# A change to a kernel

A Trainium2 kernel in raw Bass. Each change is traced through the code before it is run; then its result is given, and at the end why.

## The inputs

From the reference program:

~~~python
D_MODEL = 1024
BATCH = 1
SEQ = 256
DEPTH = 1
RET_HEADS = 4
RET_QK_DIM = 128
RET_V_DIM = 256
RET_CHUNK = 128
RET_QK_W = RET_HEADS * RET_QK_DIM
RET_V_W = RET_HEADS * RET_V_DIM
NA_HEADS = 8
NA_HEAD_DIM = 64
NA_W = NA_HEADS * NA_HEAD_DIM
GRID_W = 64
NA_WIN_ROWS = 8
NA_WIN_COLS = 16
NA_Q_BLOCK_COLS = 16
NA_K_BLOCK_COLS = 32
NA_REL_ROWS = 2 * NA_WIN_ROWS - 1
NA_REL_COLS = 2 * NA_WIN_COLS - 1
D_FF = 2816
RMS_EPS = 1e-6
ROPE_BASE = 10000.0
NEG_INF = -1e30
MIX_SPLITS = (RET_QK_W, RET_QK_W, RET_V_W, RET_V_W, NA_W, NA_W, NA_W, D_MODEL, D_MODEL)
MIX_IN_W = sum(MIX_SPLITS)
DEPTH_2 = 2
N_MIXERS = 2
N_MOBA_LAYERS = (DEPTH_2 + 1) // 2
N_DIFF_LAYERS = DEPTH_2 // 2
MOBA_HEAD_DIM = 64
MOBA_HEADS = D_MODEL // MOBA_HEAD_DIM
MOBA_BLOCK = 256
MOBA_TOPK = 3
MOBA_Q_CHUNK = 16
DIFF_HEAD_DIM = 64
DIFF_HEADS = D_MODEL // (2 * DIFF_HEAD_DIM)
DIFF_Q_BLOCK = 128
D_FF_2 = 4 * D_MODEL
ROPE_THETA = 500000.0
MOBA_ROT = MOBA_HEAD_DIM // 4
LN_EPS = 1e-5
def setup_inputs(seed=0):
    out = dict(first_inputs(seed))
    for name, value in second_inputs(seed + 1).items():
        if name != "x":
            out[name + "_2"] = value
    return out
def setup_inputs(seed=0):
    import zlib
    import numpy as np
    out = dict(_drawn_inputs(seed))
    spreads = {}
    factors = {'na_rel_bias': 8.0,
     'ffn2_post_norm': 3.357,
     'diff_lam_q1_2': 5.783,
     'diff_lam_k1_2': 4.168,
     'diff_lam_k2_2': 3.695,
     'diff_subln_g_2': 8.0}
    for name, (base, spread) in spreads.items():
        noise = np.random.default_rng([zlib.crc32(name.encode()), seed]).standard_normal(out[name].shape)
        drawn = base * np.exp(spread * noise) if base else spread * noise
        out[name] = __import__('jax').numpy.asarray(drawn.astype(out[name].dtype))
    for name, factor in factors.items():
        out[name] = (out[name] * factor).astype(out[name].dtype)
    return out
~~~

## The kernel

This version passes the check below. Parts that the changes do not touch are left out, as marked.

~~~python
from contextlib import ExitStack
import math
import numpy as np
import concourse.bass as bass
from concourse import mybir
ALU = mybir.AluOpType
ACT = mybir.ActivationFunctionType
AX = mybir.AxisListType
F32 = mybir.dt.float32
F32R = mybir.dt.float32r
U32 = mybir.dt.uint32
I32 = mybir.dt.int32
P = 128
SEQ = 256
NT = SEQ // P
D = 1024
KD = D // P
BANK = 512
D_FF = 2816
FF_B = 256
N_FF = D_FF // FF_B
D_MLP = 4096
MLP_B = 512
N_MLP = D_MLP // MLP_B
# ... lines 25 to 27 left out
UNIT = 2048
# ... lines 29 to 32 left out
NA_H, NA_D = 8, 64
# ... lines 34 to 38 left out
HD = 64
# ... lines 40 to 47 left out
N_MIX = len(MIX_BLOCKS)
QKV_BLOCKS = [("q", 0), ("k", 0), ("v", 0), ("q", 1), ("k", 1), ("v", 1)]
# ... lines 50 to 53 left out
U_MOBA = U_FFN2 + 3 * N_FF
U_MLP1 = U_MOBA + 2 * len(QKV_BLOCKS) + 4
U_DIFF = U_MLP1 + 4 * N_MLP
U_MLP2 = U_DIFF + 2 * len(QKV_BLOCKS) + 4
# ... lines 58 to 62 left out
PB_MIX, PB_MOBA = 0, N_MIX
PB_DIFF = N_MIX + len(QKV_BLOCKS)
S_FFN1, S_MIX, S_FFN2, S_MOBA, S_MLP1, S_DIFF, S_MLP2 = range(7)
LAST_UNIT = {S_FFN1: U_MIX - 1, S_MIX: U_FFN2 - 1, S_FFN2: U_MOBA - 1, S_MOBA: U_MLP1 - 1, S_MLP1: U_DIFF - 1,
             S_DIFF: U_MLP2 - 1, S_MLP2: N_UNITS - 1}
CH_NA, CH_RET, CH_MERGED, CH_MOBA_O, CH_DIFF_O = 0, 4, 12, 20, 28
RMS_STAGES, LN_STAGES = (S_FFN1, S_MIX, S_FFN2), (S_MOBA, S_MLP1, S_DIFF)
BY_UNIT = (S_MIX, S_MOBA, S_DIFF)
LATE = (S_MLP1, S_MLP2)
ROOTED = (S_MOBA, S_MLP1, S_DIFF, S_MLP2)
PARTS_BEFORE = {S_FFN1: 0, S_MIX: 3, S_FFN2: 5, S_MOBA: 8, S_MLP1: 10, S_DIFF: 13, S_MLP2: 15}
OUT_BANK = {S_FFN1: 0, S_MIX: 4, S_FFN2: 0, S_MOBA: 4, S_MLP1: 0, S_DIFF: 4, S_MLP2: 0}
# ... lines 75 to 86 left out
def by_pairs(b, t, h):
    return h == 0 and (1 <= b and t == 0 or b == S_DIFF)
def pair_no(b, t):
    return b + (b > S_DIFF) + t
# ... lines 91 to 117 left out
        self.sem, self.n = sem, 0
# ... lines 119 to 123 left out
def two_blocks_kernel(nc, d, out):
    with ExitStack() as ctx:
        def sb(name, shape, dt=F32):
            return ctx.enter_context(nc.sbuf_tensor(name, shape, dt))
        def sem(name):
            return ctx.enter_context(nc.semaphore(name))
# ... lines 130 to 165 left out
        rstd = sb("rstd", [P, NT])
        sq_x = sb("sq_x", [P, NT])
        rstd_x = sb("rstd_x", [P, NT])
        newton = sb("newton", [P, 4, 4 * NT])
        moments = sb("moments", [P, NT, 2])
        head_sq = sb("head_sq", [P, 4, NT])
        head_rstd = sb("head_rstd", [P, 4 * NT])
        head_eps = sb("head_eps", [P, 4, NT])
        head_root = sb("head_root", [P, 2, 2 * NT])
        shift = sb("shift", [P, NT])
        top = sb("top", [P, 2, 2, NT])
        total = sb("total", [P, 4, 4])
        inv = sb("inv", [P, 4])
# ... lines 179 to 184 stand in the diff
            return ps[:, b * BANK:(b + n) * BANK]
        def part(off, n, t=None):
            v = area[:, off:off + n]
            return v if t is None else v.rearrange("p (t n) -> p t n", t=t)
# ... lines 189 to 201 stand in the diff
        stage = [part(7168, 1024, NT), part(8192, 1024, NT)]
        bias = [part(10240, 512, NT), part(10752, 512, NT)]
        scr = [part(11264 + 512 * i, 512) for i in range(5)]
        ret_probs, decays = scr[0:2], scr[2:4]
        decay_tmp = scr[4]
        na_scores, na_probs, na_probsT = scr[0], scr[1:3], scr[3:5]
        q2T = [part(0, 1024, 4), part(1024, 1024, 4)]
        k2T = [part(2048, 1024, 4), part(3072, 1024, 4)]
        v2 = part(4096, 2048, NT)
        stage2 = [part(6144, 1024, NT), part(7168, 1024, NT)]
        o2 = part(8192, 2048, NT)
        probs = [part(10240, 768), part(11008, 768)]
        moba_probsT = part(11776, 768)
        probs_w, diff_probsT = part(11776, 384), part(12160, 384)
        rope2_t = [part(12544 + 128 * i, 128, NT) for i in range(4)]
        causal = part(13056, 3 * P)
        rot2 = part(13440, 4 * 8 * ROT).rearrange("p (c t n) -> p c t n", c=2, t=NT)
        vec_rows, later_rows, adab_rows = area[0:32, 0:P], area[0:64, 4608:4608 + P], area[0:96, 4608 + P:4608 + 2 * P]
        rel = area[0:REL_USED * NA_H, 11264 - P:11264]
# ... lines 221 to 225 left out
        turned_lo, turned_sum, turned_sq = part(0, 512, 2), part(512, 512, 2), part(1024, 512, 2)
# ... lines 227 to 229 left out
        row_ffn = part(12288, D)
        lam_in, lam_prod = part(4096, 4 * HD, 4), part(4096 + 4 * HD, HD)
        ada_mlp = part(4096, 2 * UNIT)
        squares_of = aux[:, 3584:4096].rearrange("p (t n) -> p t n", t=NT)
        quarter_f32 = [aux[:, 3072:3584], aux[:, 3584:4096]]
        sq_dump = part(0, 4 * BANK, 4)
# ... lines 236 to 242 left out
        sq_done = sem("sq_done")
        shift_done = sem("shift_done")
        x_quarter, z_quarter = sem("x_quarter"), sem("z_quarter")
        xT_done, xT_out, xT_lo_done = sem("xT_done"), sem("xT_out"), sem("xT_lo_done")
        var_done, root_done = sem("var_done"), sem("root_done")
        xT_pair, xT_lo_pair = sem("xT_pair"), sem("xT_lo_pair")
        z_half, xT_half = sem("z_half"), sem("xT_half")
        third_part_taken = sem("third_part_taken")
        xT_hi_pair, xT_hi_done = sem("xT_hi_pair"), sem("xT_hi_done")
        norm_in, norm_root = sem("norm_in"), sem("norm_root")
        chunksT = sem("chunksT")
        ch_act, ch_lo = sem("ch_act"), sem("ch_lo")
        x_new = sem("x_new")
# ... lines 256 to 261 stand in the diff
        vec_step, pool_step = sem("vec_step"), sem("pool_step")
        ld_ident, ld_x = sem("ld_ident"), [[sem(f"ld_x{t}{h}") for h in range(2)] for t in range(NT)]
        table_zero, still_zero = sem("table_zero"), sem("still_zero")
        first_landed, first_hi, first_lo = sem("first_landed"), sem("first_hi"), sem("first_lo")
        first_x, first_x_hi = sem("first_x"), sem("first_x_hi")
        ld_gain = sem("ld_gain")
        ld_vec, ld_vec2, ld_const, ld_row, ld_tab = sem("ld_vec"), sem("ld_vec2"), sem("ld_const"), sem("ld_row"), sem("ld_tab")
        vecT, vec_out, c_done = sem("vecT"), sem("vec_out"), sem("c_done")
        small_exp, small_in = sem("small_exp"), sem("small_in")
        exponent_done, decay_done = sem("exponent_done"), sem("decay_done")
        ret_s, ret_p, ret_y, ret_sq, ret_out = (sem("ret_" + n) for n in ("scores", "probs", "sums", "squares", "out"))
        gate_rg, gated, half_merged, merged = sem("gate_rg"), sem("gated"), sem("half_merged"), sem("merged")
        rel_zero, rel_in, rel_out, bias_in = (sem(n) for n in ("rel_zero", "rel_in", "rel_out", "bias_in"))
# ... lines 275 to 293 left out
        def out_part(s, t, n):
            return bank(OUT_BANK[s] + 2 * t + n)
# ... lines 296 to 302 left out
        def _(sp):
# ... lines 304 to 404 left out
            qkv_out(U_MOBA, d["moba_w_in_2"][0], d["moba_w_out_2"][0])
            mlp(U_MLP1, 0)
            qkv_out(U_DIFF, d["diff_w_in_2"][0], d["diff_w_out_2"][0])
# ... lines 408 to 423 left out
        def _(pe):
# ... lines 425 to 430 left out
            def in_unit(u, lhs, c0, banks, first, last, ch=None, part=False, tiles=range(NT), middle=None):
# ... lines 432 to 434 left out
                for t in tiles:
                    for k in range(4):
# ... lines 437 to 441 left out
                        mm = three(bank(banks[t]), lhs[0][:, c, tile(t)], lhs[1][:, c, tile(t)], rhi[:, k, :],
# ... lines 443 to 445 left out
                    elif part:
                        mm.then_inc(part_done, 1)
            def down_part(u, h, c0, t, n, first, last):
                rhi = hi_w[:, ring_slot(u), :].rearrange("p (k n) -> p k n", k=2)
                rlo = lo_w[:, ring_slot(u), :].rearrange("p (k n) -> p k n", k=2)
                for k in range(2):
                    mm = three(bank(2 * t + n), h[0][:, h[2] + c0 + k, tile(t)], h[1][:, h[2] + c0 + k, tile(t)],
# ... lines 453 to 486 left out
            def x_quarter_T(b, t, h, src):
# ... lines 488 to 491 left out
                else:
                    pe.wait_ge(z_quarter, quarter(b - 1 - S_MOBA, t, h))
# ... lines 494 to 497 left out
            def entry_unit(u, b, t, block, half, between=None):
# ... lines 499 to 505 left out
                for k in range(4):
# ... lines 507 to 510 left out
                    mm = three(bank(4 + 2 * block + t), xT_hi[:, 4 * half + k, tile(t)], xT_lo[:, 4 * half + k, tile(t)],
# ... lines 512 to 514 left out
            def late_T(b, pair):
                if pair == 0:
                    pe.wait_ge(z_half, LATE.index(b) + 1)
                else:
                    pe.wait_ge(z_quarter, quarter(b - 1 - S_MOBA, 0, 0))
# ... lines 520 to 525 left out
            def by_high(u, t, k):
                c, rhi = 4 * u + k, opening_parts(u)[0]
                pe.matmul(bank(4 + t), xT_hi[:, c, tile(t)], rhi[:, k, :], start=c == 0, stop=False)
                pe.matmul(bank(4 + t), xT_lo[:, c, tile(t)], rhi[:, k, :], start=False, stop=False)
            def by_low(u, t, k):
                c, rlo = 4 * u + k, opening_parts(u)[1]
                return pe.matmul(bank(4 + t), xT_hi[:, c, tile(t)], rlo[:, k, :], start=False, stop=c == KD - 1)
# ... lines 533 to 589 left out
            def late_entry(u0, b):
# ... lines 591 to 593 left out
                def x_high(u, block, half, t, ks, parts=(0, 1)):
                    for k in ks:
                        for part in parts:
                            mm = pe.matmul(bank(4 + 2 * block + t), xT_hi[:, 4 * half + k, tile(t)], weights(u)[part][:, k, :],
                                           start=half == 0 and k == 0 and part == 0, stop=False)
                    return mm
                def x_low(u, block, half, t, ks):
                    for k in ks:
                        mm = pe.matmul(bank(4 + 2 * block + t), xT_lo[:, 4 * half + k, tile(t)], weights(u)[0][:, k, :],
# ... lines 603 to 640 left out
            def transposes(src, col0, n, off0):
                for c in range(n):
                    for t in range(NT):
                        off = off0 + c * SEQ + t * P
                        mm = pe.transpose(ps[:, off:off + P], src[:, t, col0 + c * P:col0 + (c + 1) * P], ident[:, :])
                return mm
# ... lines 647 to 659 left out
            def later_vectors_T():
                pe.wait_ge(ld_vec2, VEC_LOADS_2)
                off = 2 * BANK
                pe.transpose(ps[:, off:off + 64], later_rows[0:64, 0:P], ident[0:64, 0:64])
                pe.transpose(ps[:, off + P:off + P + 96], adab_rows[:, :], ident[0:96, 0:96]).then_inc(vecT, 1)
# ... lines 665 to 694 left out
            def mlp(s, u0, b0, t0):
                def up_turned(j):
# ... lines 697 to 704 left out
                    for f in range(2):
                        dst, cols = bank(pair + f), slice(f * P, (f + 1) * P)
# ... lines 707 to 736 left out
            def proj(u0, pb, b, half, tiles=range(NT)):
                if b >= 2 and half == 0 and 0 in tiles:
                    pe.wait_ge(proj_out, pb + b - 1)
# ... lines 740 to 746 left out
            idle_products(3)
            pe.wait_ge(ld_ident, 16)
            x_quarter_T(0, 0, 0, x)
            pe.wait_ge(ld_gain, 16)
            pe.transpose(ps[:, 2 * BANK:2 * BANK + KD], vec_rows[0:KD, :], ident[0:KD, 0:KD]).then_inc(vecT, 1)
            idle_products(3)
            first_unit()
            pe.wait_ge(ld_vec, VEC_LOADS)
            pe.transpose(ps[:, 3 * BANK:3 * BANK + 32], vec_rows[0:32, :], ident[0:32, 0:32]).then_inc(vecT, 1)
            second_unit()
            for t in range(NT):
                entry_unit(U_FFN1 + 2, 0, t, 1, 0)
# ... lines 759 to 776 stand in the diff
                    for m in range(NT):
                        off = (2 + h % 2) * BANK + t * RET_DV
                        mm = pe.matmul(ps[:, off:off + RET_DV],
                                       ret_probs[h % 2][:, m * SEQ + t * P:m * SEQ + (t + 1) * P],
# ... lines 781 to 787 stand in the diff
                for e in range(2):
# ... lines 789 to 795 stand in the diff
                pe.wait_ge(na_shares, h + 1)
                pe.wait_ge(ret_out, RET_H)
                if h >= 1:
                    pe.wait_ge(at_p, h)
                for m in range(NT):
                    for t in range(NT):
                        off = 2 * BANK + m * SEQ + t * P
                        src = na_probs[h % 2][:, t * SEQ + m * P:t * SEQ + (m + 1) * P]
                        mm = pe.transpose(ps[:, off:off + P], src, ident[:, :])
                mm.then_inc(at_t, 1)
            def na_outputs_of(pair):
                pe.wait_ge(at_p, 2 * pair + 2)
                pe.wait_ge(proj_out, PB_MIX + 7)
                pe.wait_ge(ch_lo, CH_NA + pair)
                for m in range(NT):
                    for e in range(2):
                        h = 2 * pair + e
                        mm = pe.matmul(ps[NA_D * e:NA_D * e + NA_D, 3 * BANK:3 * BANK + SEQ], nv[:, m, h * NA_D:(h + 1) * NA_D],
                                       na_probsT[e][:, m * SEQ:(m + 1) * SEQ], start=m == 0, stop=m == NT - 1)
                mm.then_inc(at_o, 2)
            for b in range(N_MIX):
                for half in range(2):
# ... lines 818 to 833 stand in the diff
                        ret_scores(slot - 8)
                    if 0 <= slot - 18 < NA_H and slot % 2 == 0:
                        na_outputs_of(slot // 2 - 9)
                    if 0 <= slot - 16 < NA_H:
                        na_weights_T(slot - 16)
                    if 0 <= slot - 14 < NA_H and slot % 2 == 0:
                        na_scores_of(slot // 2 - 7)
            pe.wait_ge(gated, 2)
            pe.wait_ge(at_p, NA_H)
            pe.wait_ge(ch_lo, CH_NA + 4)
            chunks_of(y_nat, 0, KD, 0)
            u = U_MIX + 2 * N_MIX
            for n in range(2):
                pe.wait_ge(proj_out, PB_MIX + N_MIX - 1 + n)
# ... lines 848 to 855 left out
            in_unit(u + 5, xT, 4, [2, 3], False, True)
            pe.wait_ge(half_merged, 2)
            pe.wait_ge(ch_lo, CH_MERGED + 4)
            in_unit(u + 6, hT, 0, [4, 6], True, False)
            pe.wait_ge(merged, 2)
            chunks_of(g_ret, BANK, 4, 0)
            for t in range(NT):
                in_unit(u + 7, hT, 0, [5, 7], True, False, tiles=[t])
                in_unit(u + 8, xT, 4, [4, 6], False, True, CH_MERGED, part=True, tiles=[t])
                if t == 1:
                    for h in range(2):
                        x_quarter_T(S_FFN2, 0, h, x)
                in_unit(u + 9, xT, 4, [5, 7], False, True, CH_MERGED, part=True, tiles=[t])
# ... lines 869 to 875 stand in the diff
                        pe.wait_ge(at_m, ab + 4)
                    transposes(stage2[n % 2], 0, 4, 0).then_inc(headT, 1)
                def scores(c):
                    half, j = c // 4, c % 4
                    pe.wait_ge(headT_out, hb + 2 * half + 2)
                    pe.wait_ge(at_m, ab + c)
                    for e in range(2):
                        row = slice(HD * e, HD * e + HD)
                        pe.matmul(ps[:, e * BANK:e * BANK + P], q2T[half][row, j, 0:P], k2T[half][row, j, 0:P],
                                  start=True, stop=True)
                        mm = pe.matmul(ps[:, e * BANK + P:e * BANK + 3 * P], q2T[half][row, j, P:SEQ],
                                       k2T[half][row, j, :], start=True, stop=True)
                    mm.then_inc(at_s, 1)
# ... lines 889 to 906 left out
                def outputs(c):
                    pe.wait_ge(at_p, ab + c + 1)
                    outputs_taken(c)
                    pe.wait_ge(proj_out, pb + 3 * (c // 4) + 3)
# ... lines 911 to 927 left out
                def outputs_T(pair):
                    pe.wait_ge(at_out, 2 * pair + 2)
                    pe.wait_ge(at_norm, NORMED[pair])
                    if pair < 2:
                        pe.wait_ge(proj_out, pb + 5)
# ... lines 933 to 942 left out
                def last_chunks(n, t, ks):
# ... lines 944 to 946 left out
                    for k in ks:
                        if t == 0:
                            pe.wait_ge(ch_lo, ch_o + 4 + k + 1)
                        mm = three(bank(4 + n + 2 * t), xT_hi[:, 4 + k, tile(t)], xT_lo[:, 4 + k, tile(t)],
# ... lines 951 to 957 left out
                for slot, between, events in DIFF_SLOTS if diff else MOBA_SLOTS:
                    if 3 <= slot < 14:
                        for t in range(NT):
                            if slot < 12:
                                proj(u0, pb, slot // 2, slot % 2, tiles=[t])
                            else:
# ... lines 964 to 966 left out
                                if slot == 12 and (t == 1 or not diff):
                                    pe.wait_ge(proj_out, pb + 5 + t)
# ... lines 969 to 976 left out
                            last_chunks(n, 0, range(4)).then_inc(part_done, 1)
                        last_chunks(0, 1, range(4)).then_inc(w_used, 1)
                        last_chunks(1, 1, (0, 1, 2))
                        late_T(s + 1, 0)
                        last_chunks(1, 1, (3,)).then_inc(w_used, 1)
                        late_T(s + 1, 1)
                    for event in events:
                        do[event[0]](int(event[1:]))
                    if slot == 3:
                        if not diff:
                            modulation_rows()
                        else:
# ... lines 989 to 997 stand in the diff
            def split_hi(u):
                if u >= N_UNITS:
                    return
                act.wait_ge(w_landed[ring_slot(u)], landed(u))
                act.activation(hi_w[:, ring_slot(u), :], w_raw[:, ring_slot(u), :], ACT.Copy).then_inc(w_hi, 1)
            def split_hi_half(u, h):
                cols = slice(h * UNIT // 2, (h + 1) * UNIT // 2)
                act.wait_ge(w_landed[ring_slot(u)], landed(u))
                ins = act.activation(hi_w[:, ring_slot(u), cols], w_raw[:, ring_slot(u), cols], ACT.Copy)
                if h == 1:
                    ins.then_inc(w_hi, 1)
            def chunk_his(first, n, off, dst, dst0, scale=None):
                for k in range(n):
                    act.wait_ge(chunksT, first + (k | 1) + 1 - (CH_RET + KD if first >= CH_DIFF_O else CH_RET))
# ... lines 1012 to 1014 left out
            def quarter_out(b, t, h, scale, offset=None):
# ... lines 1016 to 1019 left out
                for c in range(4):
                    k = 4 * h + c
                    src = bank(quarter_bank(b, t, h))[:, c * P:(c + 1) * P]
# ... lines 1023 to 1030 left out
            def late_pair(b, pair):
                scale, offset = aff_a[:, b - S_MOBA, :], aff_b[:, b - S_MOBA, :]
# ... lines 1033 to 1037 left out
                if pair == 0:
                    for c in range(2):
                        src = bank(chunk_bank(b, 0, 0, c))[:, c * P:(c + 1) * P]
# ... lines 1041 to 1043 left out
                for c in (2 * pair, 2 * pair + 1):
                    src = bank(chunk_bank(b, 0, 0, c))[:, c * P:(c + 1) * P]
# ... lines 1046 to 1051 left out
            def normalise(s, t):
                act.wait_ge(shift_done, 2 * (s - S_MOBA) + t + 1)
# ... lines 1054 to 1080 left out
            def after_ln(s, next_unit):
                b = s + 1
                scale, offset = aff_a[:, b - S_MOBA, :], aff_b[:, b - S_MOBA, :]
                root_of(s, 0)
                if b in LATE:
                    act.wait_ge(shift_done, 2 * (s - S_MOBA) + 1)
# ... lines 1087 to 1148 left out
            def mlp(u0, b0, t0):
                def activation(b, i):
# ... lines 1151 to 1154 left out
                    act.activation(act_s, bank(pair, 2).rearrange("p (t n) -> p t n", t=NT), ACT.Relu)\
                       .then_inc(act_done, 1)
                def hidden_hi(b, i):
# ... lines 1158 to 1160 left out
                    act.activation(hi[:, c0:c0 + 4, :], bank(pair, 2).rearrange("p (c n) -> p c n", c=4),
                                   ACT.Copy).then_inc(hidT_hi, 1)
                def low_part(j):
# ... lines 1164 to 1166 left out
                    pair = bank(4 + 2 * (j % 2), 2).rearrange("p (f s n) -> p f s n", f=2, s=2)
# ... lines 1168 to 1219 left out
            split_hi(2)
            for t in range(NT):
                x_squares(-1, t)
            for u in range(3, AHEAD):
                split_hi(u)
            act.wait_ge(vec_out, 2)
            act.activation(c_act[:, :], vec_cols[:, C_C:C_C + KD], ACT.Silu).then_inc(c_done, 1)
            swiglu(U_FFN1, B_FFN1, 1, small_vectors)
            after_rms(S_FFN1, U_MIX, vec_cols[:, C_MIX:C_MIX + KD])
            def mix_out(b):
                name, j = MIX_BLOCKS[b]
                act.wait_ge(w_used, U_MIX + 2 * b + 2)
# ... lines 1232 to 1238 stand in the diff
                    act.wait_ge(gated, 2)
                if name == "gn":
                    act.wait_ge(ret_y, RET_H)
                func = {"rg": ACT.Silu, "gr": ACT.Sigmoid, "gn": ACT.Sigmoid}.get(name, ACT.Copy)
                col = slice(j * BANK, (j + 1) * BANK)
                for t in range(NT):
                    dst = {"rq": stage[0][:, t, :], "rk": stage[1][:, t, :], "nq": stage[0][:, t, :],
                           "nk": stage[1][:, t, :], "rv": v_nat[:, t, col], "nv": nv[:, t, :],
                           "rg": silu_rg[j][:, t, :], "gr": g_ret[:, t, col], "gn": g_na[:, t, col]}[name]
                    ins = act.activation(dst, bank(4 + 2 * (b % 2) + t), func, scale=rstd_x[:, t:t + 1])
                ins.then_inc(proj_out, 1)
            u = U_MIX
            for slot in range(2 * N_MIX):
                if slot % 2 == 0 and slot >= 2:
                    mix_out(slot // 2 - 1)
                if 0 <= slot - 17 < NA_H:
# ... lines 1255 to 1258 left out
                    act.activation(na_probsT[h % 2], bank(2), ACT.Copy).then_inc(at_p, 1)
# ... lines 1260 to 1274 left out
                if 0 <= slot - 15 < NA_H:
# ... lines 1276 to 1284 left out
                if 0 <= slot - 19 < NA_H and slot % 2 == 1:
# ... lines 1286 to 1300 left out
            after_rms(S_FFN2, U_MOBA, aff_a[:, 0, :], aff_b[:, 0, :])
            def attention(u0, pb, hb, ab, ch_o, diff):
                def project_out(b):
# ... lines 1304 to 1306 left out
                    if name != "v" and j == 1:
                        act.wait_ge(headT, hb + n - 1)
                    for t in range(NT):
                        dst = v2[:, t, j * BANK:(j + 1) * BANK] if name == "v" else stage2[n % 2][:, t, :]
                        ins = act.activation(dst, bank(4 + 2 * (b % 2) + t), ACT.Copy)
                    ins.then_inc(proj_out, 1)
# ... lines 1313 to 1354 left out
                def last_heads_out():
                    act.wait_ge(headT, hb + 4)
                    act.wait_ge(headT_out, hb + 3)
                    act.activation(k2T[1], bank(0, 2).rearrange("p (c n) -> p c n", c=4), ACT.Copy).then_inc(headT_out, 1)
# ... lines 1359 to 1409 left out
                    pair_his(2)
                    pair_his(3)
                    split_hi(u0 + 18)
                else:
                    weights_out(5)
                    output_hi(4)
                    exps(7)
                    weights_out(6)
                    output_hi(5)
                    split_hi(u0 + 16)
                    weights_out(7)
                    output_hi(6)
                    split_hi(u0 + 17)
# ... lines 1423 to 1433 stand in the diff
            act.wait_ge(shift_done, NT * (S_MLP2 - S_MOBA) + 1)
            z = zt[:, 0, half_cols(1)]
            act.activation(z, z, ACT.Identity, scale=rstd[:, 0:1], bias=shift[:, 0:1]).then_inc(side_normed, 1)
            act.wait_ge(last_centre, 1)
            act.wait_ge(last_sum, 1)
            act.activation(sq_dump[:, 0, :], zt[:, 1, half_cols(1)], ACT.Square, scale=1.0 / 32.0, bias=last[:, 1:2],
                           accum_out=last[:, 5:6]).then_inc(last_squares, 1)
            act.wait_ge(last_var, 1)
            act.wait_ge(last_squares, 1)
            act.activation(root[:, 1:2], last[:, 6:7], ACT.Sqrt, scale=-1.0, bias=last[:, 5:6]).then_inc(last_root, 1)
        @block.vector
        def _(vec):
            steps = Steps(vec_step)
# ... lines 1447 to 1529 left out
            def rms_part(s, row, weight, t, n):
# ... lines 1531 to 1533 left out
                steps.inc(vec.scalar_tensor_tensor(out=zt[:, t, half_cols(n)], in0=out_part(s, t, n), scalar=weight,
                                                   in1=row[:, half_cols(n)], op0=ALU.mult, op1=ALU.mult))
# ... lines 1536 to 1545 left out
            def after_rms(s, next_unit, row, weight):
                b = s + 1
                rms_part(s, row, weight, 0, 0)
                rms_part(s, row, weight, 0, 1)
# ... lines 1550 to 1552 left out
                rms_part(s, row, weight, 1, 0)
                quarter_split(b, 0, 1)
                rms_part(s, row, weight, 1, 1)
# ... lines 1556 to 1561 left out
            def ln_gated(s, t, h):
                wait_part(vec, s, t, h)
                if (t, h) == (0, 0):
                    vec.wait_ge(ld_row, 16 * 3 * (s - S_MOBA + 2))
# ... lines 1566 to 1641 left out
            def x_update(s, t):
                vec.wait_ge(z_quarter, quarter(s - S_MOBA, t, 1))
# ... lines 1644 to 1702 left out
            def piece_half(p, half, buf):
                vec.wait_ge(mod_landed[half], 16 * p + 16)
                acc = piece_acc[:, 0, :]
                for k in range(4):
                    c = 4 * half + k
                    row = buf[:, half * UNIT + k * BANK:half * UNIT + (k + 1) * BANK]
                    if c == 0:
                        if p >= 1:
                            vec.wait_ge(piece_done, p)
                        ins = vec.tensor_scalar(acc, row, c_act[:, 0:1], None, ALU.mult)
                    else:
                        vec.wait_ge(mod_step, KD * p + c)
                        ins = vec.scalar_tensor_tensor(out=acc, in0=row, scalar=c_act[:, c:c + 1], in1=acc,
# ... lines 1716 to 1780 left out
            def mlp(u0, b0, t0, s_before, p0=None):
# ... lines 1782 to 1786 left out
                def turned_square(j):
                    pair = bank(4 + 2 * (j % 2), 2).rearrange("p (f s n) -> p f s n", f=2, s=2)
# ... lines 1789 to 1910 left out
            second = [bank(quarter_bank(0, 1, 0))[:, c * P:(c + 1) * P] for c in range(4)]
# ... lines 1912 to 1939 left out
            for slot in range(2 * N_MIX):
                if 0 <= slot - 15 < NA_H:
# ... lines 1942 to 1951 left out
                    then(vec.scalar_tensor_tensor(out=na_scores, in0=bank(h % 2), scalar=-NA_D ** -0.5,
# ... lines 1953 to 1956 left out
                if 0 <= slot - 16 < NA_H:
# ... lines 1958 to 1966 left out
                if slot in (2, 4):
                    n = slot // 2 - 1
                    vec.wait_ge(proj_out, PB_MIX + n + 1)
                    if n == 1:
                        vec.wait_ge(rot_done, 1)
                    for t in range(NT):
                        rows = stage[n][:, t, :].rearrange("p (h c n) -> p h c n", h=RET_H, c=2)
                        a, b = rows[:, :, 0, :], rows[:, :, 1, :]
                        cos, sin = (rot1[:, i, t, :].unsqueeze(1).broadcast_to([P, RET_H, 64]) for i in range(2))
                        tm = [rope1_t[i].rearrange("p (h n) -> p h n", h=RET_H) for i in range(4)]
                        vec.tensor_tensor(tm[0], a, cos, ALU.mult)
                        vec.tensor_tensor(tm[1], b, sin, ALU.mult)
                        vec.tensor_tensor(tm[2], a, sin, ALU.mult)
                        then(vec.tensor_tensor(tm[3], b, cos, ALU.mult))
                        vec.tensor_tensor(a, tm[0], tm[1], ALU.subtract)
                        ins = vec.tensor_tensor(b, tm[2], tm[3], ALU.add)
# ... lines 1983 to 1993 stand in the diff
                    vec.wait_ge(decay_done, h + 1)
                    if h >= 2:
                        vec.wait_ge(ret_y, h - 1)
                    vec.scalar_tensor_tensor(out=ret_probs[h % 2], in0=bank(h % 2), scalar=RET_DK ** -0.5,
                                             in1=decays[h % 2], op0=ALU.mult, op1=ALU.mult).then_inc(ret_p, 1)
                if slot in (5, 6, 10, 11):
                    h = (5, 6, 10, 11).index(slot)
                    if h >= 2:
                        vec.wait_ge(ret_p, h - 1)
                    then(vec.tensor_scalar(decay_tmp, relu_t[0], decay[:, h:h + 1], None, ALU.mult))
                    vec.scalar_tensor_tensor(out=decays[h % 2], in0=relu_t[1], scalar=decay[:, RET_H + h:RET_H + h + 1],
                                             in1=decay_tmp, op0=ALU.mult, op1=ALU.add).then_inc(exponent_done, 1)
                if 0 <= slot - 11 < RET_H:
# ... lines 2007 to 2014 left out
                if slot in (16, 18):
                    j = slot // 2 - 8
                    vec.wait_ge(proj_out, PB_MIX + 8 + j)
# ... lines 2018 to 2020 left out
                if 0 <= slot - 19 < NA_H and slot % 2 == 1:
# ... lines 2022 to 2026 left out
            def both(first):
                return bank(first, 2).rearrange("p (t n) -> p t n", t=NT)
# ... lines 2029 to 2032 left out
            for n in range(2):
                vec.wait_ge(w_used, u + n + 1)
                vec.wait_ge(proj_out, PB_MIX + N_MIX)
# ... lines 2036 to 2046 left out
            split_lo(u + 4 + AHEAD)
            chunk_los(CH_MERGED, 4, lambda k: 6 * BANK + k * SEQ, hT_hi, hT_lo, 0)
            split_lo(u + 5 + AHEAD)
            merge(1)
            split_lo(u + 6 + AHEAD)
            chunk_los(CH_MERGED + 4, 4, lambda k: k * SEQ, xT_hi, xT_lo, 4)
            split_lo(u + 7 + AHEAD)
            after_rms(S_MIX, U_FFN2, row_a, 1.0)
            swiglu(U_FFN2, B_FFN2, 0, PIECES[0], PIECES[1], sums=first_modulation)
            after_rms(S_FFN2, U_MOBA, row_ffn, 0.5)
            def attention(u0, pb, hb, ab, ch_o, diff):
                def rotate(n):
                    buf = stage2[n % 2]
# ... lines 2060 to 2066 stand in the diff
                    tm = [r.rearrange("p t (h n) -> p t h n", n=ROT) for r in rope2_t]
                    vec.tensor_tensor(tm[0], a, cos, ALU.mult)
                    vec.tensor_tensor(tm[1], b, sin, ALU.mult)
                    vec.tensor_tensor(tm[2], a, sin, ALU.mult)
                    then(vec.tensor_tensor(tm[3], b, cos, ALU.mult))
                    vec.tensor_tensor(a, tm[0], tm[1], ALU.subtract)
                    vec.tensor_tensor(b, tm[2], tm[3], ALU.add).then_inc(rot_done, 1)
                def heads_out(n):
                    vec.wait_ge(headT, hb + n + 1)
                    dst = [q2T[0], k2T[0], q2T[1], k2T[1]][n]
                    vec.tensor_copy(dst, bank(0, 2).rearrange("p (c n) -> p c n", c=4)).then_inc(headT_out, 1)
                def scores(c):
                    vec.wait_ge(at_s, ab + c + 1)
# ... lines 2080 to 2085 left out
                    for e in range(2):
                        for t, cols in enumerate([slice(0, P), slice(P, 3 * P)]):
                            ins = vec.tensor_tensor_reduce(
                                out=probs[c % 2][:, e * 3 * P:(e + 1) * 3 * P][:, cols], in0=bank(e)[:, cols],
# ... lines 2090 to 2226 left out
                else:
                    scores(4)
                    shares(4)
                    scores(5)
                    split_lo(u0 + 15)
                    scores(6)
                    shares(5)
                    outputs(4)
                    shares(6)
                    scores(7)
                    shares(7)
                    outputs(5)
                    split_lo(u0 + 16)
# ... lines 2240 to 2250 stand in the diff
        @block.gpsimd
        def _(pool):
            def vector(dst, src):
                pool.dma_start(dst, src).then_inc(ld_vec2, 16)
            pool.memset(rel[:, :], 0.0).then_inc(rel_zero, 1)
            pool.wait_ge(first_landed, 32)
            for col, name in ((C_MIX, "mix_pre_norm"), (C_F2, "ffn2_pre_norm"), (C_C, "c_2")):
                pool.dma_start(vec_rows[col:col + KD, :], d[name].rearrange("o (k p) -> (o k) p", p=P)).then_inc(ld_vec, 16)
            def const(dst, src):
                pool.dma_start(dst, src).then_inc(ld_const, 16)
            def row(dst, src):
                pool.dma_start(dst, src.to_broadcast([P, D])).then_inc(ld_row, 16)
            ada = [d["ada_w_2"][layer].rearrange("(k p) n -> p k n", p=P) for layer in range(2)]
# ... lines 2264 to 2285 left out
            row(row_ffn, d["ffn1_post_norm"])
# ... lines 2287 to 2289 left out
            for h in range(NA_H):
                pool.dma_start(rel[h * REL_USED:(h + 1) * REL_USED, pad:pad + REL_C],
                               d["na_rel_bias"][0, h, 8 - GRID_R:7 + GRID_R, :]).then_inc(rel_in, 16)
            pool.wait_ge(rel_in, 16 * NA_H)
            pool.dma_start(rel_dram.rearrange("r (q c) -> r q c", c=P),
                           rel.unsqueeze(1).broadcast_to([REL_USED * NA_H, GRID, P])).then_inc(rel_out, 16)
            pool.wait_ge(rel_out, 16)
            def bias_of(h):
                if h >= 2:
                    pool.wait_ge(at_m, h - 1)
                for r in range(GRID_R):
                    src = bass.AP(tensor=rel_dram.tensor, offset=(h * REL_USED + GRID_R - 1 - r) * GRID * P + GRID - 1,
                                  ap=[[P - 1, GRID], [GRID * P, GRID_R], [1, GRID]])
                    rows = slice((r % 2) * GRID, (r % 2 + 1) * GRID)
                    dst = bias[h % 2][rows, r // 2, :].rearrange("p (k c) -> p k c", c=GRID)
                    pool.dma_start(dst, src).then_inc(bias_in, 16)
                pool.wait_ge(bias_in, 64 * (h + 1))
            pool.wait_ge(mod_step, KD * PIECES[0])
            row(row_a, d["mix_post_norm"])
# ... lines 2309 to 2315 stand in the diff
            pool.wait_ge(xT_lo_done, quarter(S_FFN2, 1, 1))
            modulation(PIECES[0], PIECES[1], aux)
            pool.wait_ge(x_quarter, quarter(S_FFN2, 1, 1))
            pool.dma_start(causal, d["causal"]).then_inc(ld_tab, 16)
            pool.dma_start(rot2.rearrange("p c t n -> p (c t n)"), d["rot2"]).then_inc(ld_tab, 16)
            pool.wait_ge(mod_row, 1)
            pool.dma_start(mod_dram[0:64, :], mod_rows[0:64, :]).then_inc(mod_st, 16)
            pool.wait_ge(mod_st, 16)
            for n, s in enumerate((S_MOBA, S_MLP1, S_DIFF, S_MLP2)):
                layer, j = n // 2, n % 2
                r0 = 48 * layer + 24 * j + 16
                row(row_a, mod_dram[r0:r0 + KD, :].rearrange("k p -> (k p)").unsqueeze(0))
                row(row_g, d["ln_g_2"][layer, j:j + 1, :])
                row(row_b, d["ln_b_2"][layer, j:j + 1, :])
                if s == S_MLP2:
                    continue
                if s == S_MOBA:
# ... lines 2333 to 2340 left out
            pool.wait_ge(ld_row, 16 * 3 * (S_MLP2 - S_MOBA + 2))
# ... lines 2342 to 2367 left out
def kernel(**inputs):
# ... lines 2369 to 2372 left out
    for name, value in {**inputs, **_tables()}.items():
        a = np.ascontiguousarray(value)
        arrays[f"in_{name}"] = a
        aps[name] = nc.dram_tensor(f"in_{name}", a.shape, mybir.dt.from_np(a.dtype), kind="ExternalInput").ap()
    out = nc.dram_tensor("out_0", (1, SEQ, D), F32, kind="ExternalOutput").ap()
    two_blocks_kernel(nc, aps, out)
    return run(nc, [arrays], core_ids=[0]).results[0]["out_0"]
~~~

## The check

Each version is built for the chip and then run in the instruction-level simulator with its race detector on. The run must end, and the outputs must be finite and agree with the reference within bounds. A version can fail by a data race, a semaphore race, a deadlock, NaN or inf, wrong values, a read of memory that it has not written, or a refusal by the build. The simulator fills memory that was never written with NaN and refuses most reads of bytes that still belong to an earlier tile.

## Change 1, to the kernel above

~~~diff
--- before.py
+++ after.py
@@ -179,6 +179,7 @@
         bst = sb("bst", [P, NT, 2, 6])
         last = sb("last", [P, 8])
         rel_dram = nc.dram_tensor("rel_scratch", (REL_USED * NA_H, GRID * P), F32, kind="Internal").ap()
+        head_dram = nc.dram_tensor("head_scratch", (4, P, 1024), F32, kind="Internal").ap()
         mod_dram = nc.dram_tensor("mod_scratch", (96, P), F32, kind="Internal").ap()
         ps = ctx.enter_context(nc.psum_tensor("ps", [P, 8 * BANK], F32))
         def bank(b, n=1):
@@ -189,13 +190,12 @@
         act_s = part(0, NT * MLP_B, NT)
         hid = part(1024, NT * MLP_B, NT)
         zt = part(2048, NT * D, NT)
-        qT = part(0, 1024, 4)
-        kT = part(1024, 1024, 4)
+        mix_heads = [part(off, 1024) for off in (0, 1024, 4096, 5120)]
+        qT, kT, nqT, nkT = [v.rearrange("p (n c t) -> p c t n", c=4, t=NT) for v in mix_heads]
+        turned = part(9216, 1024)
         g_ret = part(0, 2048, NT)
         v_nat = part(2048, 2048, NT)
         g_na = v_nat
-        nqT = part(4096, 1024, 4)
-        nkT = part(5120, 1024, 4)
         nv = part(6144, 1024, NT)
         y_nat = part(7168, 2048, NT)
         silu_rg = [part(0, 1024, NT), part(1024, 1024, NT)]
@@ -256,6 +256,7 @@
         xsq_done, rstd_x_done = sem("xsq_done"), sem("rstd_x_done")
         proj_out = sem("proj_out")
         rot_done, headT, headT_out = sem("rot_done"), sem("headT"), sem("headT_out")
+        head_turned, head_saved, head_landed = sem("head_turned"), sem("head_saved"), sem("head_landed")
         mod_landed = [sem("mod_landed0"), sem("mod_landed1")]
         mod_step = sem("mod_step")
         piece_done, mod_sums = sem("piece_done"), sem("mod_sums")
@@ -759,18 +760,17 @@
             swiglu(S_FFN1, U_FFN1, B_FFN1, None)
             entry(U_MIX, S_MIX, x)
             def ret_scores(h):
-                pe.wait_ge(headT_out, 3)
+                pe.wait_ge(head_landed, 2 * 64)
                 if h >= 2:
                     pe.wait_ge(ret_p, h - 1)
                 for m in range(NT):
                     off = (h % 2) * BANK + m * SEQ
-                    mm = pe.matmul(ps[:, off:off + SEQ], kT[:, h, m * P:(m + 1) * P], qT[:, h, :],
+                    mm = pe.matmul(ps[:, off:off + SEQ], kT[:, h, m], qT[:, h],
                                    start=True, stop=True)
                 mm.then_inc(ret_s, 1)
             def ret_outputs(h):
                 pe.wait_ge(ret_p, h + 1)
                 pe.wait_ge(proj_out, PB_MIX + 5 + h // 2)
-                pe.wait_ge(headT_out, 4)
                 if h >= 2:
                     pe.wait_ge(ret_out, h - 1)
                 for t in range(NT):
@@ -781,7 +781,7 @@
                                        v_nat[:, m, h * RET_DV:(h + 1) * RET_DV], start=m == 0, stop=m == NT - 1)
                 mm.then_inc(ret_y, 1)
             def na_scores_of(pair):
-                pe.wait_ge(headT_out, 4)
+                pe.wait_ge(head_landed, 4 * 64)
                 pe.wait_ge(ret_p, RET_H)
                 if pair >= 1:
                     pe.wait_ge(at_m, 2 * pair)
@@ -789,7 +789,7 @@
                     row = slice(NA_D * e, NA_D * e + NA_D)
                     for t in range(NT):
                         off = e * BANK + t * SEQ
-                        mm = pe.matmul(ps[:, off:off + SEQ], nqT[row, pair, t * P:(t + 1) * P], nkT[row, pair, :],
+                        mm = pe.matmul(ps[:, off:off + SEQ], nqT[row, pair, t], nkT[row, pair],
                                        start=True, stop=True)
                 mm.then_inc(at_s, 2)
             def na_weights_T(h):
@@ -818,16 +818,9 @@
                     slot = 2 * b + half
                     if slot >= 3:
                         proj(U_MIX, PB_MIX, b, half)
-                    if half == 1 and 1 <= b <= 4:
-                        n = b - 1
-                        if n < 2:
-                            pe.wait_ge(rot_done, n + 1)
-                        else:
-                            pe.wait_ge(proj_out, PB_MIX + n + 1)
-                            pe.wait_ge(headT_out, n - 1)
-                        transposes(stage[n % 2], 0, 4, 2 * (n % 2) * BANK).then_inc(headT, 1)
-                        if n == 0:
-                            later_vectors_T()
+                    if slot == 3:
+                        pe.wait_ge(rot_done, 1)
+                        later_vectors_T()
                     if 0 <= slot - 10 < RET_H:
                         ret_outputs(slot - 10)
                     if 0 <= slot - 8 < RET_H:
@@ -869,7 +862,7 @@
             swiglu(S_FFN2, U_FFN2, B_FFN2, x, (0, PIECES_A))
             def attention(s, u0, pb, hb, ab, ch_o, diff):
                 def heads_T(n):
-                    pe.wait_ge(rot_done, hb - 2 + n + 1)
+                    pe.wait_ge(rot_done, hb + 2 + n + 1)
                     if n >= 1:
                         pe.wait_ge(headT_out, hb + n)
                     if n >= 2:
@@ -989,9 +982,9 @@
                             quadrant_sums(PIECES_A, N_PIECE - PIECES_A, 3)
                     if slot == 5 and diff:
                         modulation_rows_2()
-            attention(S_MOBA, U_MOBA, PB_MOBA, 4, NA_H, CH_MOBA_O, False)
+            attention(S_MOBA, U_MOBA, PB_MOBA, 0, NA_H, CH_MOBA_O, False)
             mlp(S_MLP1, U_MLP1, B_MLP1, T_MLP1)
-            attention(S_DIFF, U_DIFF, PB_DIFF, 8, NA_H + 8, CH_DIFF_O, True)
+            attention(S_DIFF, U_DIFF, PB_DIFF, 4, NA_H + 8, CH_DIFF_O, True)
             mlp(S_MLP2, U_MLP2, B_MLP2, T_MLP2)
         @block.scalar
         def _(act):
@@ -1232,7 +1225,7 @@
                 if b == 0:
                     act.wait_ge(rstd_x_done, 2)
                 if b in (2, 3):
-                    act.wait_ge(headT, b - 1)
+                    act.wait_ge(head_turned, b - 1)
                 if name == "rg" and j == 0:
                     act.wait_ge(ret_s, RET_H)
                 if name == "gr":
@@ -1423,11 +1416,11 @@
                     output_hi(7)
                     split_hi(u0 + 18)
                     act.activation(table_in[:, 2:3], table_in[:, 0:1], ACT.Sqrt)
-            attention(U_MOBA, PB_MOBA, 4, NA_H, CH_MOBA_O, False)
+            attention(U_MOBA, PB_MOBA, 0, NA_H, CH_MOBA_O, False)
             after_ln(S_MOBA, U_MLP1)
             mlp(U_MLP1, B_MLP1, T_MLP1)
             after_ln(S_MLP1, U_DIFF)
-            attention(U_DIFF, PB_DIFF, 8, NA_H + 8, CH_DIFF_O, True)
+            attention(U_DIFF, PB_DIFF, 4, NA_H + 8, CH_DIFF_O, True)
             after_ln(S_DIFF, U_MLP2)
             mlp(U_MLP2, B_MLP2, T_MLP2)
             root_of(S_MLP2, 0)
@@ -1983,11 +1976,15 @@
                         if t == 0:
                             then(ins)
                     ins.then_inc(rot_done, 1)
-                if slot in (4, 6, 8, 10):
-                    n = slot // 2 - 2
-                    vec.wait_ge(headT, n + 1)
-                    vec.tensor_copy([qT, kT, nqT, nkT][n], bank(2 * (n % 2), 2).rearrange("p (c n) -> p c n", c=4))\
-                       .then_inc(headT_out, 1)
+                if slot in (2, 4, 6, 8):
+                    n = slot // 2 - 1
+                    vec.wait_ge(proj_out, PB_MIX + n + 1)
+                    if n < 2:
+                        vec.wait_ge(rot_done, n + 1)
+                    if n >= 1:
+                        vec.wait_ge(head_saved, 16 * n)
+                    vec.transpose(turned.rearrange("p (b j c t) -> p t c b j", b=4, j=32, c=4),
+                                  stage[n % 2].rearrange("p t (c b i) -> p t c b i", b=4, i=32)).then_inc(head_turned, 1)
                 if 0 <= slot - 9 < RET_H:
                     h = slot - 9
                     vec.wait_ge(ret_s, h + 1)
@@ -2060,7 +2057,7 @@
                     vec.wait_ge(proj_out, pb + 3 * (n // 2) + n % 2 + 1)
                     if n == 0:
                         vec.wait_ge(ld_tab, 16 * 5)
-                    vec.wait_ge(rot_done, hb - 2 + n)
+                    vec.wait_ge(rot_done, hb + 2 + n)
                     rows = buf.rearrange("p t (h n) -> p t h n", n=HD)
                     a, b = rows[:, :, :, 0:ROT], rows[:, :, :, ROT:2 * ROT]
                     cos, sin = (rot2[:, i, :, :].rearrange("p t (h n) -> p t h n", n=ROT) for i in range(2))
@@ -2240,11 +2237,11 @@
                     outputs(6)
                     split_lo(u0 + 17)
                     outputs(7)
-            attention(U_MOBA, PB_MOBA, 4, NA_H, CH_MOBA_O, False)
+            attention(U_MOBA, PB_MOBA, 0, NA_H, CH_MOBA_O, False)
             after_ln(S_MOBA, U_MLP1)
             mlp(U_MLP1, B_MLP1, T_MLP1, S_MOBA, PIECES[0] + PIECES[1])
             after_ln(S_MLP1, U_DIFF)
-            attention(U_DIFF, PB_DIFF, 8, NA_H + 8, CH_DIFF_O, True)
+            attention(U_DIFF, PB_DIFF, 4, NA_H + 8, CH_DIFF_O, True)
             after_ln(S_DIFF, U_MLP2)
             mlp(U_MLP2, B_MLP2, T_MLP2, S_DIFF)
             finish()
@@ -2309,7 +2306,17 @@
             for i in range(2):
                 pool.dma_start(relu_t[i], d["relu_t"][i]).then_inc(ld_tab, 16)
             pool.dma_start(rot1.rearrange("p c t n -> p (c t n)"), d["rot1"]).then_inc(ld_tab, 16)
-            for h in range(NA_H):
+            for h in range(2):
+                bias_of(h)
+            for n in range(4):
+                pool.wait_ge(head_turned, n + 1)
+                pool.dma_start(head_dram[n], turned).then_inc(head_saved, 16)
+                pool.wait_ge(head_saved, 16 * (n + 1))
+                rows_of = head_dram[n].rearrange("(a i) (b r) -> b i a r", a=4, b=4)
+                for b in range(4):
+                    dst = mix_heads[n][32 * b:32 * b + 32, :].rearrange("p (a r) -> p a r", a=4)
+                    pool.dma_start(dst, rows_of[b]).then_inc(head_landed, 16)
+            for h in range(2, NA_H):
                 bias_of(h)
             pool.wait_ge(x_quarter, quarter(S_MIX, 1, 1))
             row(row_ffn, d["ffn2_post_norm"])
~~~

### Trace

**Step 1. The hunks.**
- Declares `head_dram`, an internal DRAM tensor (4, 128, 1024) F32.
- `qT, kT, nqT, nkT` become views "p (n c t) -> p c t n" of `mix_heads`, at area offsets 0, 1024, 4096, 5120. New `turned` at 9216..10240.
- New semaphores `head_turned`, `head_saved`, `head_landed`.
- PE `ret_scores` waits `head_landed` 128. Its operands become `kT[:, h, m]` and `qT[:, h]`. `ret_outputs` loses its `headT_out` wait.
- PE `na_scores_of` waits `head_landed` 256 and uses new slices.
- PE slot loop: the four head transposes (banks 0..3) go. `later_vectors_T` stays at slot 3 after `rot_done` 1.
- `rot_done` offset `hb - 2` becomes `hb + 2`. Attention bases 4 and 8 become 0 and 4 on PE, ACT and DVE.
- ACT: blocks 2 and 3 wait `head_turned` instead of `headT`.
- DVE: PSUM copies at slots 4..10 become `vec.transpose` from `stage` to `turned` at slots 2..8.
- Pool: after `bias_of(0)` and `bias_of(1)`, four rounds of save to DRAM plus four landing DMAs, then the remaining biases.

**Step 2. Index map of the round trip.**
`stage` is read as (t, c, b, i) and `turned` written as (t, c, b, j), with strides 1, 2, 256, 8. For partition 32a+j, a 32×32 transpose gives turned[32a+i, 256b+8j+2c+t] = stage[32a+j, t, 128c+32b+i]. The Trainium skill's VectorE page states that the engine transposes 32×32 blocks only, and that is what this uses.
`rows_of[b]` is [32, 4, 256] over (i, a, r). The destination is partitions 32b..32b+31, columns 256a+r. So heads[32b+i, 8(32a+j)+2c+t] holds feature 32b+i of head c at token 128t+32a+j. The view (n c t) with n = 32a+j reads exactly that. Last case: b=3, i=31, a=3, j=31, c=3, t=1 gives partition 127, column 8·127+7 = 1023, in bounds. Values agree with the removed transposes.

**Step 3. Operand forms.**
The transpose output has four free dims, which fits four step/count pairs. The DMA destination takes its partitions from dim 0 only. `kT[:, h, m]` is [128, 128] at step 8. `qT[:, h]` is [128, 2, 128] against a flat 256-column output: the element counts agree, 256 and 256. Whether the builder wants equal ranks is not shown.

**Step 4. Attention counters.**
Mix increments `rot_done` twice (n = 0, 1) and now `headT` and `headT_out` zero times. Moba: old `hb - 2` = 2, new `hb + 2` = 2. Diff: old 6, new 4 + 2 = 6. Moba's first `headT` wait is 0 + 0 + 1 = 1, met by its first transpose. Four transposes in Moba take it to 4, Diff's base. The counts close.

**Step 5. `stage` reuse.**
Blocks 0 and 1 fill stage[0] and stage[1]. ACT for b=2 waits `head_turned` 1 (stage[0] read), and for b=3 waits 2 (stage[1] read). DVE n=2 at slot 6 waits `proj_out` PB_MIX+3, and n=3 at slot 8 waits PB_MIX+4. For n<2 the wait `rot_done, n + 1` covers the rotated result. `y_nat` reuses the same columns from about slot 11. DVE issues the last transpose at slot 8 and its first `ret_p` at slot 9. PE's `ret_outputs` needs that `ret_p`, so `ret_y` lies behind the transpose. The skill gives DVE's queue as strict FIFO. Consumers waiting on `ret_y` are covered.

**Step 6. Lost waits on banks.**
Does removing `headT_out` 4 leave bank 2 exposed? `later_vectors_T` writes bank 2 at slot 3. In the passing code the n=1 transposes overwrote banks 2 and 3 after only `rot_done` 2, so that wait had to order the hidden reader. Now `ret_outputs(0)` waits `ret_p` 1, issued on DVE after its own `rot_done` 2 wait. Closed transitively. The removed copies no longer read banks 0..3, so their waits have nothing left to protect.

**Step 7. `later_rows` under `nqT`.**
Columns 4608..4863 lie within mix_heads[2]. The n=2 landing needs `head_turned` 3, hence `proj_out` PB_MIX+3, hence `w_used` U_MIX+6, posted by PE after slot 3. Closed.

**Step 8. `turned`.**
Save n reads it. Transpose n+1 waits `head_saved, 16 * n` with its own n one higher (16, 32, 48). Closed among these users. The placement of `rope1_t`, `relu_t` and `rot1` is in left-out lines. If any shares 9216..10240 there would be another conflict, such as the slot 4 rope, which does not wait `head_saved`. That cannot be settled here.

**Step 9. DRAM ordering.**
Pool waits `head_saved` 16, 32, 48, 64 before reading head_dram[n]. Each value counts one save, and the next save is issued only after that wait. This follows the skill's DMA rule to wait for the earlier DMA's full count. Closed.

**Step 10. `head_landed`.**
Increments: `pool.dma_start(dst, rows_of[b]).then_inc(head_landed, 16)`, four DMAs per n, 64 per n, all on one semaphore. Pool never waits `head_landed`. PE waits `2 * 64` at slot 8 for n=0 and n=1.
Can anything but the first eight DMAs meet 128? n=2 is held by `head_turned` 3 and `head_saved` 48. `head_turned` 3 comes from DVE slot 6, which needs `proj_out` PB_MIX+3 and `head_saved` 32. None of these requires n=1's landings: `head_saved` 32 is the save before those landings are issued. Nor do they require PE to have passed its slot 8 wait, since PE supplies block 2 from slots 4 and 5.
So the n=2 landings may be in flight beside n=1's. Example: n=0 has given 64, n=1 has given 56 of 64, n=2 has given 8. The count is 128 and part of kT is not landed. n=3's landings are possible contributors too, as its chain (`proj_out` PB_MIX+4, `head_saved` 48) has no such wait either.

**Step 11. Does queue order save it?**
All landings issue from Pool. The DMA page says each of 16 engines posts its own +1, that nothing orders DMAs across engines, and that two DMAs in flight sharing one semaphore can pass a wait before the earlier one has fully landed. So issue order does not close it. By contrast `bias_of` waits `bias_in, 64 * (h + 1)` before issuing the next head's DMAs. PE's 256 wait is sound, being the total of all sixteen.

**Step 12. Progress.**
Pool's first two biases need no `at_m`. The head rounds need only PE, ACT and DVE progress up to slot 8, before any NA bias is consumed. `bias_of(2)` comes after the rounds, before NA softmax starts at slot 15. No cycle appears in the printed lines.

**Step 13. Weighing.**
The layout, counters, stage and DRAM waits hold. The certain structural fault is the PE wait for `head_landed` 128, which unordered increments of later rounds can meet. It is also a possible early read of kT, but the ambiguity is at the wait itself, before the matmul reads. Ranked behind it are a conflict on `turned` with hidden scratch, and a refusal over the 3-D moving operand; neither is shown. The forecast is a report of a semaphore race at `ret_scores`.

Verdict before the run: it fails with a semaphore race (chance of passing: 12 in 100).

### Result

The version passed the check. It also gave the right result on a Trainium2 chip.

## Why change 1 passed

A near version deadlocked:

~~~text
DeadlockException: Deadlock detected!
simulate(): machine quiescent with 44 timeline(s) still parked — deadlock:
  core 0 I-11049: parked on SemWait { wait: SyncWait { sync_type: semaphore, id: 213, ant_name: Some("mod_row"), wait_mode: sem_ge_imm, wait_value: Some(1), wait_reg: None }, receive_overhead_ns: 8 }
  core 0 I-324: parked on SemWait { wait: SyncWait { sync_type: semaphore, id: 108, ant_name: Some("w_used"), wait_mode: sem_ge_imm, wait_value: Some(107), wait_reg: None }, receive_overhead_ns: 0 }
[cut]
~~~

From that version to this one:

~~~diff
--- before.py
+++ after.py
@@ -1417,9 +1417,9 @@
                     split_hi(u0 + 18)
                     act.activation(table_in[:, 2:3], table_in[:, 0:1], ACT.Sqrt)
-            attention(U_MOBA, PB_MOBA, 4, NA_H, CH_MOBA_O, False)
+            attention(U_MOBA, PB_MOBA, 0, NA_H, CH_MOBA_O, False)
             after_ln(S_MOBA, U_MLP1)
             mlp(U_MLP1, B_MLP1, T_MLP1)
             after_ln(S_MLP1, U_DIFF)
-            attention(U_DIFF, PB_DIFF, 8, NA_H + 8, CH_DIFF_O, True)
+            attention(U_DIFF, PB_DIFF, 4, NA_H + 8, CH_DIFF_O, True)
             after_ln(S_DIFF, U_MLP2)
             mlp(U_MLP2, B_MLP2, T_MLP2)
@@ -2238,9 +2238,9 @@
                     split_lo(u0 + 17)
                     outputs(7)
-            attention(U_MOBA, PB_MOBA, 4, NA_H, CH_MOBA_O, False)
+            attention(U_MOBA, PB_MOBA, 0, NA_H, CH_MOBA_O, False)
             after_ln(S_MOBA, U_MLP1)
             mlp(U_MLP1, B_MLP1, T_MLP1, S_MOBA, PIECES[0] + PIECES[1])
             after_ln(S_MLP1, U_DIFF)
-            attention(U_DIFF, PB_DIFF, 8, NA_H + 8, CH_DIFF_O, True)
+            attention(U_DIFF, PB_DIFF, 4, NA_H + 8, CH_DIFF_O, True)
             after_ln(S_DIFF, U_MLP2)
             mlp(U_MLP2, B_MLP2, T_MLP2, S_DIFF)
~~~

The easiest place to break is `pe.wait_ge(head_landed, 2 * 64)`, because all sixteen landing DMAs raise one semaphore. The n=2 landings follow `pool.wait_ge(head_saved, 16 * (n + 1))`, here 48. That save was issued on Pool after the n=1 landings. By the Trainium skill's DMA page, all 16 engines post a SWDGE increment, and each is a strongly ordered write that lands only after that engine's earlier writes. So 48 implies that the n=1 landings and their increments have landed, and 128 is exact. 256 is the whole total. That the detector reasons this way is likely; it reported nothing.

The other risk is the renumbering. Mix now gives `headT` nothing and `rot_done` 2. The near version kept 4 and 8 on ACT and DVE. With `hb` 4, DVE's `vec.wait_ge(rot_done, hb + 2 + n)` asks for 6 at n=0 when only 2 exist, and `headT` would be asked for 5 when PE gives 1. PE then never gets its first `rot_done` 3. The slot table is left out, but PE then likely never reaches `modulation_rows()`, which fits the parked `mod_row` 1 wait. The `w_used` 107 wait is likely downstream; the message as cut names neither `rot_done` nor `headT`. With 0 and 4 the waits are 2 and 6, both met. The deciding rule, that every engine's base equals the increments already made, comes from the code.

The trace in hindsight. Step 10 went wrong: "None of these requires n=1's landings", said of a chain that includes `head_saved` 48. It treated the wait as covering only save n=2 and never asked what else its full count proves. The printed loop issues the n=1 landings, then `pool.dma_start(head_dram[n], turned).then_inc(head_saved, 16)` for n=2, and waits for its full count before any n=2 landing. Its example of 64 + 56 + 8 therefore cannot occur.

Step 11 cited the page's shared-semaphore warning, which concerns DMAs in flight together, but left out the same page's strongly ordered increment. That pair is separated by a completed save. Step 13 then called the fault certain.

Step 4 was sound and covers exactly what the near version got wrong. Step 6 partly inferred a hidden reader's ordering from the old code having passed. Step 3 left open a 256-column operand that the build accepted. Step 12 put `bias_of(2)` before the NA softmax starts, but its `pool.wait_ge(at_m, h - 1)` asks for `at_m` 1, which only the first NA head's work can give; its finding of no cycle still stands.

To carry over. When several DMA rounds on Pool's queue share a semaphore, check whether a fully awaited DMA issued between the rounds already proves the earlier ones landed. When a phase stops raising a shared counter, recompute the base passed on every engine.
